# A change to a kernel

A Trainium2 kernel in raw Bass. Each change is traced through the code before it is run; then its result is given, and at the end why.

## The inputs

From the reference program:

~~~python
D_MODEL = 1024
BATCH = 1
SEQ = 256
DEPTH = 2
HEAD_DIM = 64
NSA_HEADS = 6
NSA_KV_GROUPS = 2
NSA_REP = NSA_HEADS // NSA_KV_GROUPS
N_BRANCH = 3
CMP_LEN = 32
CMP_STRIDE = 16
CMP_HIDDEN = 2 * HEAD_DIM
SEL_BLOCK = 64
SEL_TOP_N = 16
WINDOW = 512
NSA_Q_BLOCK = 32
MLA_HEADS = 5
MLA_Q_RANK = 256
MLA_KV_RANK = 128
MLA_NOPE_DIM = 64
MLA_ROPE_DIM = 32
MLA_V_DIM = 64
ATTN_Q_BLOCK = 128
RET_HEADS = 5
RET_CHUNK = 128
ROPE_THETA = 500000.0
PARTIAL_ROPE_DIM = HEAD_DIM // 4
RET_THETA = 10000.0
D_FF = 4 * D_MODEL
NORM_EPS = 1e-6
NEG_INF = -1e30
FORCE_SCORE = 1e9
NSA_Q_W = NSA_HEADS * HEAD_DIM
NSA_KV_W = NSA_KV_GROUPS * HEAD_DIM
NSA_GATE_W = NSA_HEADS * N_BRANCH
MLA_OUT_W = MLA_HEADS * MLA_V_DIM
RET_W = RET_HEADS * HEAD_DIM
MIX_WIDTH = NSA_Q_W + MLA_OUT_W + RET_W
IN_SIZES = (NSA_Q_W, NSA_KV_W, NSA_KV_W, NSA_KV_W, NSA_KV_W, NSA_KV_W, NSA_KV_W, NSA_GATE_W,
            MLA_Q_RANK, MLA_KV_RANK, MLA_ROPE_DIM, RET_W, RET_W, RET_W, RET_W)
CONV_K = 3
def setup_inputs(seed=0):
    out = dict(first_inputs(seed))
    for name, value in second_inputs(seed + 1).items():
        if name != "x":
            out[name + "_2"] = value
    return out
def setup_inputs(seed=0):
    import zlib
    import numpy as np
    out = dict(_drawn_inputs(seed))
    spreads = {}
    factors = {'cmp_pos_k': 8.0,
     'mla_q_norm': 8.0,
     'mla_kv_norm': 8.0,
     'ret_gn_gain': 6.011,
     'pool_scale_2': 3.314,
     'q_norm_w_2': 8.0,
     'k_norm_w_2': 8.0}
    for name, (base, spread) in spreads.items():
        noise = np.random.default_rng([zlib.crc32(name.encode()), seed]).standard_normal(out[name].shape)
        drawn = base * np.exp(spread * noise) if base else spread * noise
        out[name] = __import__('jax').numpy.asarray(drawn.astype(out[name].dtype))
    for name, factor in factors.items():
        out[name] = (out[name] * factor).astype(out[name].dtype)
    return out
~~~

## The kernel

This version passes the check below. Parts that the changes do not touch are left out, as marked.

~~~python
import concourse.bass as bass
from concourse import mybir
from contextlib import ExitStack
import numpy as np
F32 = mybir.dt.float32
I32 = mybir.dt.int32
F32R = mybir.dt.float32r
ALU = mybir.AluOpType
ACT = mybir.ActivationFunctionType
AX = mybir.AxisListType
P = 128
D = 1024
S = 256
TT = S // P
KC = D // P
LAYERS = 2
HD = 64
NSA_HEADS, REP, N_BRANCH = 6, 3, 3
CMP_LEN, CMP_STRIDE = 32, 16
N_CMP = (S - CMP_LEN) // CMP_STRIDE + 1
NP16 = 16
MLA_HEADS, MLA_Q, MLA_PE = 5, 96, 32
RET_HEADS = 5
D_FF1 = 4096
F1 = D_FF1 // P
ATTN_HEADS = 8
D_FF2 = 2816
F2 = D_FF2 // P
GATES = 3 * KC
EPS = 1e-6
NEG = -1e30
GELU_C = 0.7978845608028654
TILE = 2048
RING = 4
UNIT = TILE // 2
SPLIT = 4
assert KC * 256 == TILE
UNITS1 = ["q0", "q1", "q2", "ks", "kw", "kc", "vc", "cq0", "cq1", "ckv", "kpe", "rqa", "rqb", "rka", "rkb", "r4"]
ROPED1 = ["q0", "q1", "q2", "ks", "kw", "kc", "kpe", "rqa", "rqb", "rka", "rkb", "r4"]
UNITS2 = [f"q{b}" for b in range(4)] + [f"k{b}" for b in range(4)]
LATER2 = ["pa", "pb", "cua", "cub", "cba", "cbb", "cca", "ccb"]
MIXERS = ["P", "C", "A"]
VS, VW, GT, RV, RG = 0, 128, 256, 274, 594
TM1 = 914
TM_W = [256, 256, 256, TM1 - 768]
N_ADA, ADA_UP = 24, 10
def _up_tiles():
# ... lines 48 to 205 left out
N_CONST = _place(CONSTS, [("ident", 128), ("rotp", 128), ("rotm", 128), ("rotr", 128), ("half", 128), ("ones", 128),
# ... lines 207 to 214 left out
def constants():
# ... lines 216 to 232 left out
    put("ones", np.ones((P, P), np.float32))
# ... lines 234 to 260 left out
def trn_kernel(nc, consts, vec1, vec2, once, pos, xin, stream, out):
    ctx = ExitStack()
    with ctx:
        def sb(name, shape, dt=F32):
            return ctx.enter_context(nc.sbuf_tensor(name, shape, dt))
# ... lines 266 to 269 left out
        cst = sb("cst", [P, N_CONST])
        v1all = sb("v1all", [P, LAYERS, N_V1])
        v1 = sb("v1", [P, N_V1])
        v2all = sb("v2all", [P, LAYERS, N_V2])
        v2 = sb("v2", [P, N_V2])
        onc = sb("onc", [P, N_ONCE])
        trig = sb("trig", [P, 2, 4, S])
        ring = sb("ring", [P, RING, TILE])
        x = sb("x", [P, KC, S])
        wH = sb("wH", [P, SPLIT, UNIT], F32R)
        wL = sb("wL", [P, SPLIT, UNIT], F32R)
        h_at = nc.sbuf_base
        hH = sb("hH", [P, KC, S], F32R)
        hL = sb("hL", [P, KC, S], F32R)
# ... lines 284 to 286 left out
        region = sb("region", [P, F1 * S * 2])
# ... lines 288 to 292 left out
        nv = sb("nv", [P, 2, S])
        ny = sb("ny", [P, 2, S])
        nt2 = sb("nt2", [P, 2, S])
        rstd2 = sb("rstd2", [P, 2, S])
        nt, rstd = nt2[:, 0, :], rstd2[:, 0, :]
        tcs = sb("tcs", [P, 2, S])
        tss = sb("tss", [P, 2, S])
# ... lines 300 to 321 left out
        hid = piece(2, 32)
        gel = piece(3, 64)
        kcT = piece(NP16)
        grep = piece(2, 96)
        vbd = piece(384)
        pc = piece(192)
        pcT = piece(S)
        cst12 = piece(3, 12)
        gate = piece(TT, 18)
        gnst = piece(6, 10)
        cursor[0] = 0
        qk2 = piece(8, S)
        vv = piece(TT, 512)
        ya = piece(TT, 512)
        up_ = piece(2, 16 + S)
        sw = piece(4, 16 + S)
        yc = piece(2, S)
        cu = piece(2, S)
        cb = piece(2, S)
        cv = piece(2, 2 + S)
        cursor[0] = 0
        cursor[0] = 2048
        merged = piece(4, S)
        y1H = rounded("y1H", BIG + 8192, 4)
        y1L = rounded("y1L", BIG + 9216, 4)
        y2H = rounded("y2H", BIG + 0, 4)
        y2L = rounded("y2L", BIG + 1024, 4)
        modall = sb("modall", [P, LAYERS, 48])
        mod = sb("mod", [P, 48])
        mods = sb("mods", [P, 3, KC])
        adac = sb("adac", [P, 48])
        cb2 = onc[:, KC:KC + D]
        sm = sb("sm", [P, 2, 384])
        pr = sb("pr", [P, 2, 384])
        prT = sb("prT", [P, 2, 384])
        latsq3 = pr[:, :, :].rearrange("p a b -> p (a b)").rearrange("p (c s) -> p c s", c=3)
        nmax = sb("nmax", [P, NH1, 2])
        psumv = sb("psumv", [P, NH1, 2])
        coef = sb("coef", [P, NH1, 2])
        ada_t = big[:, 0:4, :].rearrange("p c s -> p (c s)")
        flat = lambda v: v.rearrange("p c s -> p (c s)")
        decayed = [flat(sq_h[:, 0:4, :])[:, 640:1024], flat(big[:, 6:8, :])[:, 0:384]]
        gn_squares = flat(sq_h[:, 0:3, :])[:, 0:640]
        sq2 = big[:, 8:16, :]
        raw = big[:, 0:16, :]
        mixed = big[:, 16:24, :].rearrange("p a s -> p (a s)").rearrange("p (t f) -> p t f", t=TT)
        fk = [big[:, 16 + 2 * j:18 + 2 * j, :].rearrange("p a s -> p (a s)")[:, 0:480]
              .rearrange("p (m g n) -> p m g n", m=16, g=2) for j in range(2)]
        xk = [big[:, 20 + 2 * j:22 + 2 * j, :] for j in range(2)]
        cqn = big[:, 3:6, :]
        acc = [bank(f"acc{i}") for i in range(BANKS)]
        ps_s = [bank(f"ps_s{i}") for i in range(2)]
        ps_t = bank("ps_t")
        ps_o = bank("ps_o")
        def C(name, rows=P):
            at, w = CONSTS[name]
            return cst[0:rows, at:at + w]
        def V1(name, i=None):
            at, w = VEC1[name]
            return v1[:, at:at + w] if i is None else v1[:, at + i:at + i + 1]
        def V2(name, i=None):
            at, w = VEC2[name]
            return v2[:, at:at + w] if i is None else v2[:, at + i:at + i + 1]
        decay = C("decay").rearrange("p (h s) -> p h s", h=RET_HEADS)
        invc = C("invc").rearrange("p (b s) -> p b s", b=2)
        inputs_in = sem("inputs_in")
        got = [sem(f"got{i}") for i in range(RING)]
        acc_full = sem("acc_full")
        acc_drained = [sem(f"acc_drained{i}") for i in range(BANKS)]
        x_ready = sem("x_ready")
        vec_ready = sem("vec_ready")
        trig_arg = sem("trig_arg")
        trig_ready = sem("trig_ready")
        sq_ready = sem("sq_ready")
        y_ready = sem("y_ready")
# ... lines 397 to 427 left out
        gn_y = sem("gn_y")
# ... lines 429 to 477 left out
        r4 = [nv[:, 0, :], nv[:, 1, :], ny[:, 0, :], ny[:, 1, :]]
# ... lines 479 to 527 left out
        def _(pe):
# ... lines 529 to 594 left out
            def sum_squares(name, base):
                sq = sq_in if name == "ss2" else sq_h
                a = open_acc(name)
                for c in range(KC):
                    if c % 2 == 0:
                        pe.wait_ge(sq_ready, base + c // 2 + 1)
                    last = pe.matmul(a[:, 0:S], C("ones"), sq[:, c, :], start=c == 0, stop=c == KC - 1)
# ... lines 602 to 608 left out
            def attention(head, n, base, filler):
                L = state["layer"]
                for i in range(n + 2):
# ... lines 612 to 617 left out
                    if 1 <= i <= n:
# ... lines 619 to 621 left out
                        for c in range(3):
                            last = pe.transpose(ps_t[:, c * P:(c + 1) * P], pr[:, j % 2, c * P:(c + 1) * P], C("ident"))
# ... lines 624 to 638 left out
            with pe.Fori(0, LAYERS) as L:
                enter(A1, L, TILES1, [0] * RING, SU1, 0)
                sum_squares("ss1", L * 8)
                def rot1(u):
                    drained(u)
                    i = UNITS1.index(u)
                    if u == "kpe":
                        rotate(u, C("rotm")[0:96, 0:96], raw[0:96, i, :], slice(0, 96))
                    else:
                        rotate(u, C("rotr" if u[0] == "r" else "rotp"), raw[:, i, :])
# ... lines 649 to 654 left out
                pe.matmul(a[:, 0:S], C("ones"), latsq3[:, 0, :], start=True, stop=False)
                pe.matmul(a[:, 0:S], C("ones"), latsq3[:, 1, :], start=False, stop=True).then_inc(acc_full, 1)
                pe.wait_ge(latsq, L * 3 + 3)
                a = open_acc("ssk")
                pe.matmul(a[:, 0:S], C("ones"), latsq3[:, 2, :], start=True, stop=True).then_inc(acc_full, 1)
# ... lines 660 to 683 left out
                def mla_rotate(hh):
                    drained(f"mq{hh}")
                    rotate(f"mq{hh}", C("rotm")[0:96, 0:96], qm[0:96, hh, :], slice(0, 96))
# ... lines 687 to 720 left out
                def compressed_transposes():
                    pe.wait_ge(pc_ready, L + 1)
                    a = open_acc("ct")
                    for t in range(TT):
                        last = pe.transpose(a[0:96, t * P:(t + 1) * P], pc[:, 96 * t:96 * t + 96], C("ident"))
# ... lines 726 to 769 left out
                for c in range(KC):
                    a = open_acc(f"mt{c}")
                    for t in range(TT):
                        last = pe.transpose(a[:, t * P:(t + 1) * P], mixed[:, t, c * P:(c + 1) * P], C("ident"))
# ... lines 774 to 784 left out
            with pe.Fori(0, LAYERS) as L:
                enter(A2, L, TILES2, VISITS2, SU2, LO2)
                sum_squares("ss1", L * 8 + Q2)
                for i, u in enumerate(STEPS2):
# ... lines 789 to 792 left out
                    if i in SQUARES_AT:
# ... lines 794 to 796 left out
                        pe.matmul(a[:, :], C("half"), sq2[:, 2 * b:2 * b + 2, :], start=True, stop=True).then_inc(acc_full, 1)
                    if i in ROTATE_AT:
# ... lines 799 to 801 left out
                        pe.matmul(a[:, :], C("rotp"), qk2[:, 2 * b:2 * b + 2, :], start=True, stop=True).then_inc(acc_full, 1)
# ... lines 803 to 815 left out
                for c in range(4):
                    a = open_acc(f"yt{c}")
                    for t in range(TT):
                        last = pe.transpose(a[:, t * P:(t + 1) * P], ya[:, t, c * P:(c + 1) * P], C("ident"))
# ... lines 820 to 823 left out
                for n in range(KC):
                    wh, wl = blocks(next_unit())
                    for name, first, k in (("P", 0, 2), ("C", 2, 2), ("A", 4, 4)):
# ... lines 827 to 842 left out
        def _(act):
            act.dma_start(v1all[:], vec1).then_inc(inputs_in, 16)
            act.dma_start(onc[:], once).then_inc(inputs_in, 16)
            act.dma_start(nv[:].bitcast(I32), pos).then_inc(inputs_in, 16)
# ... lines 847 to 853 left out
            act.activation(ada_t, cb2, ACT.Tanh, scale=0.5).then_inc(ctanh, 1)
            own = [0]
            def link(ins):
                own[0] += 1
                ins.then_inc(act_step, 1)
                act.wait_ge(act_step, own[0])
# ... lines 860 to 862 left out
            def full(tn, name, L):
                act.wait_ge(acc_full, tn.full(name, L))
                return psum_of(tn, name)
            def take(tn, name, L, dst, rows=slice(0, P), n=S, func=ACT.Copy, **kw):
                a = full(tn, name, L)
                act.activation(dst, a[rows, 0:n], func, **kw).then_inc(acc_drained[tn.bank(name)], 1)
            def square_pair(i, sq):
                act.activation(sq[:, 2 * i:2 * i + 2, :], x[:, 2 * i:2 * i + 2, :], ACT.Square).then_inc(sq_ready, 1)
            def round_h(count):
                for c in range(KC):
                    act.wait_ge(h_pre, count + (c + 1))
                    act.activation(hH[:, c, :], tmp4[c % 4], ACT.Copy).then_inc(hh_ready, 1)
            def out_and_norm(first_unit, x_count, tn, L):
                for n in range(KC):
                    feed(first_unit + n + 1 + SPLIT)
                    if n % 2 == 1:
                        act.wait_ge(x_ready, x_count + (n + 1))
                        square_pair(n // 2, sq_in)
                estimate(tn, "ss2", L, 0)
            fed = {}
            def feed_layer(tn, tiles, units, lo_base, visits, L):
                fed.update(tn=tn, tiles=tiles, units=units, visits=visits, L=L, next=0)
            def feed(count):
                tn, L = fed["tn"], fed["L"]
                for u in range(fed["next"], min(count, len(fed["units"]))):
                    t, half, _ = fed["units"][u]
                    slot = t % RING
                    if half == 0:
                        n = len([v for v in range(len(fed["tiles"])) if v % RING == slot])
                        act.wait_ge(got[slot], L * (16 * n) + 16 * (fed["visits"][slot] + t // RING + 1))
                    if u >= SPLIT:
                        act.wait_ge(acc_full, tn.full(fed["units"][u - SPLIT][2], L))
                    act.activation(wH[:, u % SPLIT, :], ring[:, slot, half * UNIT:(half + 1) * UNIT], ACT.Copy)\
                        .then_inc(hi_ready, 1)
# ... lines 897 to 903 stand in the diff
                for name in steps:
                    if "." not in name and int(name[2:]) % 2 == 1:
                        n = int(name[2:])
                        act.wait_ge(x_ready, x_count + (n + 1))
                        square_pair(n // 2, sq_h)
                    if name in release:
                        feed(release[name] + 1 + SPLIT)
            def attention(n, base, L, extra):
                for i in range(n + 1):
                    if i < n:
                        act.wait_ge(nmax_ready, L * n + (base + i + 1))
                        act.activation(pr[:, i % 2, 0:P], sm[:, i % 2, 0:P], ACT.Exp,
                                       bias=nmax[:, i, 0:1], accum_out=psumv[:, i, 0:1])
                        act.activation(pr[:, i % 2, P:3 * P], sm[:, i % 2, P:3 * P], ACT.Exp,
                                       bias=nmax[:, i, 1:2], accum_out=psumv[:, i, 1:2]).then_inc(p_ready, 1)
                    if i >= 1:
                        act.wait_ge(pt_full, L * n + (base + i))
                        act.activation(prT[:, (i - 1) % 2, :], ps_t[:, 0:3 * P], ACT.Copy).then_inc(pt_copied, 1)
                    extra(i)
            with act.Fori(0, LAYERS) as L:
                act.wait_ge(vec_ready, L + 1)
                feed_layer(A1, TILES1, SU1, 0, [0] * RING, L)
                feed(2)
                estimate(A1, "ss1", L, 0)
                round_h(L * (2 * KC))
                feed(SPLIT)
                for i, u in enumerate(UNITS1):
                    take(A1, u, L, raw[:, i, :])
                    if u in ("cq0", "cq1", "ckv"):
                        k = ("cq0", "cq1", "ckv").index(u)
                        act.wait_ge(acc_drained[A1.bank(u)], A1.drained(u, L))
                        act.activation(latsq3[:, k, :], raw[:, i, :], ACT.Square).then_inc(latsq, 1)
                    feed(i + 1 + SPLIT)
                estimate(A1, "ssq", L, 0)
                estimate(A1, "ssk", L, 1)
                for j in range(4):
                    for t in range(TT):
                        take(A1, f"tm{j}{t}", L, tokm[:, t, 256 * j:256 * j + TM_W[j]], n=TM_W[j])
                    feed(min(16 + 2 * (j + 1) + SPLIT, 24))
                act.wait_ge(acc_drained[A1.bank("tm11")], A1.drained("tm11", L))
                act.activation(gate, tokm[:, :, GT:GT + 18], ACT.Exp, scale=-1.0).then_inc(gexp, 1)
                def behind(i):
                    if i == 3:
                        act.wait_ge(ge, L * 2 + 1)
                        act.activation(gel[:, 1, 0:60], gel[:, 1, 0:60], ACT.Exp, scale=-2.0 * GELU_C).then_inc(ge, 1)
                    if i == 7:
                        act.wait_ge(csub, L + 1)
                        act.activation(pc[:], pc[:], ACT.Exp).then_inc(cexp, 1)
                    if i == 8:
                        act.activation(rgx_(), tokm[:, :, RG:RG + 320], ACT.Tanh, scale=0.5).then_inc(gexp, 1)
                    for name in behind1(i) + [n for n in behind1(i - 1) if n[:2] == "ro" and n[:3] != "rot"]:
                        n = int(name[-1]) if name[-1].isdigit() else None
                        if name[:3] == "hid":
                            take(A1, name, L, gel[:, 0, 30 * (name == "hidv"):30 * (name == "hidv") + 30], n=30)
                        elif name[:2] == "mq":
                            take(A1, name, L, qm[0:96, n, :], rows=slice(0, 96))
                        elif name[:2] == "mk":
                            take(A1, name, L, km[0:64, n, :], rows=slice(0, 64))
                        elif name[:2] == "mv":
                            take(A1, name, L, vm[:, n, :], n=320)
                        elif name == "ct":
                            take(A1, name, L, pcT[0:96, :], rows=slice(0, 96))
                        elif name[:2] == "ro" and name[:3] != "rot" and name in behind1(i - 1):
                            a = full(A1, name, L)
                            act.activation(ro_(n), a[:, 0:2 * HD].rearrange("p (t d) -> p t d", t=TT), ACT.Copy)\
                                .then_inc(acc_drained[A1.bank(name)], 1)
                    if i == 16:
                        act.wait_ge(gn_v, L + 1)
                        link(act.activation(gnst[:, 3, :], gnst[:, 2, :], ACT.Ln))
                        act.activation(gnst[:, 3, :], gnst[:, 3, :], ACT.Exp, scale=-0.5).then_inc(gn_y, 1)
                attention(NH1, 0, L, behind)
                feed(24 + SPLIT // 2)
                for c in range(KC):
                    a = full(A1, f"mt{c}", L)
                    act.activation(hH[:, c, :], a[:, 0:S], ACT.Copy).then_inc(tH_ready, 1)
                feed(24 + SPLIT)
                out_and_norm(24, L * (2 * KC), A1, L)
                round_h(L * (2 * KC) + KC)
                for n in range(F1):
                    a = full(A1, f"up{n}", L)
                    if n >= 4:
                        act.wait_ge(a_ready, L * F1 + (n - 3))
                    act.activation(r4[n % 4], a[:, 0:S], ACT.Relu).then_inc(acc_drained[A1.bank(f"up{n}")], 1)
                    act.wait_ge(acc_drained[A1.bank(f"up{n}")], A1.drained(f"up{n}", L))
                    act.activation(tmp4[n % 4], r4[n % 4], ACT.Square).then_inc(up_squared, 1)
                    act.wait_ge(up_squared, L * F1 + (n + 1))
                    act.activation(aH[:, n, :], tmp4[n % 4], ACT.Copy).then_inc(aH_ready, 1)
                    feed(32 + n + 1 + SPLIT)
                down_squares(down_steps(F1), L * (2 * KC) + KC)
                end_layer()
            estimate(AF, "ssf", 0, 0)
            for i in range(4):
                act.wait_ge(x_ready, LAYERS * 2 * KC + 2 * i + 2)
                square_pair(i, sq_h)
            end_layer()
            with act.Fori(0, LAYERS) as L:
                act.wait_ge(vec_ready, L + (LAYERS + 1))
                feed_layer(A2, TILES2, SU2, LO2, VISITS2, L)
                feed(2)
                estimate(A2, "ss1", L, 0)
                round_h(L * (2 * KC) + H2)
                feed(SPLIT)
                act.wait_ge(pad_ready, L + 1)
                for i, u in enumerate(STEPS2):
                    if u in UNITS2:
                        take(A2, u, L, raw[:, i, :])
                        if i % 2 == 1:
                            for k in (i - 1, i):
                                act.wait_ge(acc_drained[A2.bank(UNITS2[k])], A2.drained(UNITS2[k], L))
                            act.activation(sq2[:, i - 1:i + 1, :], raw[:, i - 1:i + 1, :], ACT.Square).then_inc(raw2_sq, 1)
                    elif u in ("v0", "v1"):
                        for t in range(TT):
                            take(A2, f"{u}{t}", L, vv[:, t, 256 * int(u[1]):256 * int(u[1]) + 256])
                    elif u[:2] != "cc":
                        k = LATER2.index(u)
                        take(A2, u, L, up_[:, k, 16:16 + S] if k < 2 else (cu if k < 4 else cb)[:, k % 2, :])
                    feed(units_before(i + 1) + SPLIT)
                    if i in SQUARES_AT:
                        name = f"ssp{SQUARES_AT[i]}"
                        act.wait_ge(acc_drained[A2.bank(name)], A2.drained(name, L))
                        link(act.activation(ny[:], nv[:], ACT.Ln))
                        act.activation(ny[:], ny[:], ACT.Exp, scale=-0.5).then_inc(y_ready, 1)
                for b in range(2):
                    a = full(A2, f"pw{b}", L)
                    act.activation(y1H[:, b, :], a[:, 0:S], ACT.Identity, scale=V2("pscale", b)).then_inc(ypH_ready, 1)
                for b in range(2):
                    act.wait_ge(ycf_ready, L * 2 + (b + 1))
                    act.activation(y1H[:, 2 + b, :], yc[:, b, :], ACT.Copy).then_inc(ycH_ready, 1)
                def gates(i):
                    for n in gates_at(i):
                        take(A2, f"g{n}", L, big[:, n, :], func=ACT.Tanh, scale=0.5)
                        feed(20 + n + 1 + SPLIT)
                attention(NH2, LAYERS * NH1, L, gates)
                gates(NH2 + 1)
                for c in range(4):
                    a = full(A2, f"yt{c}", L)
                    act.activation(y2H[:, c, :], a[:, 0:S], ACT.Copy).then_inc(tH_ready, 1)
                for n in range(KC):
                    feed(44 + n + 1 + SPLIT)
                    act.wait_ge(mg_ready, L * KC + (n + 1))
                    act.activation(hH[:, n, :], merged[:, n % 4, :], ACT.Copy).then_inc(mgH_ready, 1)
                out_and_norm(52, L * (2 * KC) + X2, A2, L)
                round_h(L * (2 * KC) + (H2 + KC))
                for n in range(F2):
                    a = full(A2, f"gt{n}", L)
                    if n >= 4:
                        act.wait_ge(a2_ready, L * F2 + (n - 3))
                    act.activation(r4[n % 4], a[:, 0:S], ACT.Tanh, scale=0.5).then_inc(tanh_ready, 1)
                    feed(60 + 2 * n + 1 + SPLIT)
                    act.wait_ge(aT_ready, L * F2 + (n + 1))
                    act.activation(aH[:, n, :], pair2[n % 2], ACT.Copy).then_inc(a2H_ready, 1)
                    feed(60 + 2 * n + 2 + SPLIT)
                down_squares(down_steps(F2), L * (2 * KC) + (X2 + KC))
                end_layer()
        @block.vector
        def _(dve):
            own = [0]
            def link(ins):
                own[0] += 1
                ins.then_inc(dve_step, 1)
                dve.wait_ge(dve_step, own[0])
            def end_layer():
                dve.sem_clear(dve_step)
                own[0] = 0
            turn_of_rope = [0]
            TTN, TSC, STT = nc.vector.tensor_tensor, nc.vector.tensor_scalar, nc.vector.scalar_tensor_tensor
            dve.wait_ge(inputs_in, 16 * 5)
            posf, ang, k, r = big[:, 0:2, :], big[:, 2:6, :], big[:, 6:10, :], big[:, 10:14, :]
            link(nc.vector.tensor_copy(posf, nv[:].bitcast(I32)))
            iat = CONSTS["inv"][0]
            for j in range(4):
                last = TSC(ang[:, j, :], posf[:, j // 3, :], cst[:, iat + j:iat + j + 1], None, ALU.mult)
                link(last)
            magic = 12582912.0
            turn = 2.0 * np.pi
            c1 = 6.28125
            c2 = float(np.float32(turn - c1))
            c3 = float(np.float32(turn - c1 - np.float64(np.float32(turn - c1))))
            link(TSC(k, ang, float(1.0 / turn), None, ALU.mult))
            link(TSC(k, k, magic, None, ALU.add))
            link(TSC(k, k, magic, None, ALU.subtract))
            link(STT(r, k, -c1, ang, ALU.mult, ALU.add))
            link(STT(r, k, -c2, r, ALU.mult, ALU.add))
            link(STT(r, k, -c3, r, ALU.mult, ALU.add))
            lim = 3.1415925
            TSC(trig[:, 1, :, :], r, lim, -lim, ALU.min, ALU.max).then_inc(trig_arg, 1)
            link(STT(k, r, -1.0, r, ALU.mult, ALU.max))
            TSC(trig[:, 0, :, :], k, -1.0, float(np.pi / 2), ALU.mult, ALU.add).then_inc(trig_arg, 1)
            dve.wait_ge(ctanh, 1)
# ... lines 1093 to 1109 left out
            def feed(count):
                for u in range(fed["next"], min(count, len(fed["units"]))):
                    t, half, _ = fed["units"][u]
                    dve.wait_ge(hi_ready, fed["L"] * len(fed["units"]) + (fed["lo_base"] + u + 1))
                    TTN(wL[:, u % SPLIT, :], ring[:, t % RING, half * UNIT:(half + 1) * UNIT],
                        wH[:, u % SPLIT, :].bitcast(F32), ALU.subtract).then_inc(lo_ready, 1)
                    fed["next"] = u + 1
                    kind, j = fed["tiles"][min(t + 1, len(fed["tiles"]) - 1)] if half else fed["tiles"][t - 1]
                    if kind == "ada":
                        ada(j, 1 - half, fed["L"])
# ... lines 1120 to 1132 left out
            def last_product(steps, units, turns, L, evac):
                release = {name: u for u, (_, _, name) in enumerate(units) if name.startswith("dn")}
                for name in steps:
                    if "." not in name:
                        evac(int(name[2:]))
                    if name in release:
                        feed(release[name] + 1 + SPLIT)
            def mean_square(tn, name, L, i, n):
                a = full(tn, name, L)
                TSC(nv[:, i, :], a[:, 0:S], 1.0 / n, EPS, ALU.mult, ALU.add).then_inc(acc_drained[tn.bank(name)], 1)
            def refine(i, count, v=None, y=None, t=None, dst=None):
                v = nv[:, i, :] if v is None else v
                y = ny[:, i, :] if y is None else y
                t = nt if t is None else t
                dst = rstd if dst is None else dst
                link(TTN(t, y, y, ALU.mult))
                link(STT(t, v, -0.5, t, ALU.mult, ALU.mult))
                link(STT(dst, t, 1.5, y, ALU.add, ALU.mult))
            def rope(tn, name, L, src, tab, outs, signal, rows=slice(0, P)):
                turn_of_rope[0] ^= 1
                tc, ts = tcs[:, turn_of_rope[0], :], tss[:, turn_of_rope[0], :]
                TTN(tc[rows, :], src, trig[rows, 0, tab, :], ALU.mult)
                a = full(tn, "rot_" + name, L)
                TTN(ts[rows, :], a[rows, 0:S], trig[rows, 1, tab, :], ALU.mult)\
                    .then_inc(acc_drained[tn.bank("rot_" + name)], 1)
                dve.wait_ge(acc_drained[tn.bank("rot_" + name)], tn.drained("rot_" + name, L))
                for dst, part in outs:
                    last = TTN(dst, tc[part, :], ts[part, :], ALU.add)
                last.then_inc(signal, 1)
            def scores(i, n, base, L, scale):
                if i >= 2:
                    dve.wait_ge(p_ready, L * n + (base + i - 1))
                dve.wait_ge(s_full, L * n + (base + i + 1))
                STT(sm[:, i % 2, :], ps_s[i % 2][:, 0:384], scale, C("mask"), ALU.mult, ALU.add).then_inc(s_drained, 1)
                dve.wait_ge(s_drained, L * n + (base + i + 3))
                nc.vector.tensor_reduce(nmax[:, i, 0:1], sm[:, i % 2, 0:P], AX.X, ALU.max, negate=True)
                nc.vector.tensor_reduce(nmax[:, i, 1:2], sm[:, i % 2, P:3 * P], AX.X, ALU.max, negate=True)\
                    .then_inc(nmax_ready, 1)
            with dve.Fori(0, LAYERS) as L:
                own[0] = 0
                nc.vector.tensor_copy(v1[:], v1all[:, L, :]).then_inc(vec_ready, 1)
                dve.wait_ge(vec_ready, L + 1)
                feed_layer(TILES1, SU1, 0, L)
                mean_square(A1, "ss1", L, 0, D)
                feed(2)
                dve.wait_ge(y_ready, L * Y1 + 1)
                refine(0, None)
                norm_out(lambda c: V1("ln1", c), None, L * (2 * KC))
                feed(SPLIT)
                def rope1_block(u):
                    i = UNITS1.index(u)
                    dve.wait_ge(acc_drained[A1.bank(u)], A1.drained(u, L))
                    allr = slice(0, P)
                    if u == "kpe":
                        rope(A1, u, L, raw[64:96, i, :], 1, [(km[64:96, 0, :], slice(64, 96))], rope_ready, slice(64, 96))
                        dve.wait_ge(rope_ready, L * 17 + 7)
                        nc.vector.tensor_copy(km[64:96, 1:5, :], km[64:96, 0:1, :].to_broadcast([32, 4, S]))\
                            .then_inc(km_ready, 1)
                    elif u == "kc":
                        rope(A1, u, L, raw[:, i, :], 0, [(nt, allr)], rope_ready)
                        dve.wait_ge(rope_ready, L * 17 + 6)
                        shifted(nt, 0)
                    elif u == "r4":
                        rope(A1, u, L, raw[:, i, :], 2, [(rope1[0:64, 9, :], slice(0, 64)), (rope1[0:64, 10, :], slice(64, 128))],
                             rope_ready)
                    else:
                        rope(A1, u, L, raw[:, i, :], 2 if u[0] == "r" else 0, [(rope1[:, ROPE1[u], :], allr)], rope_ready)
                def shifted(src, j):
                    cp = nc.vector.tensor_copy
                    cp(xk[j][0:64, 0, :], src[0:64, :])
                    cp(xk[j][64:128, 1, 0:S - 1], src[64:128, 1:S])
                    cp(xk[j][64:128, 0, 0:S - 1], src[0:64, 1:S])
                    link(cp(xk[j][0:64, 1, :], src[64:128, :]))
                    for g in range(2):
                        part = fk[j][:, :, g, :]
                        a0 = xk[j][:, g, 0:240].rearrange("p (n m two) -> p m two n", m=8, two=2)[:, :, 0, :]
                        a1 = xk[j][:, g, 16:256].rearrange("p (n m two) -> p m two n", m=8, two=2)[:, :, 0, :]
                        pos_ = V1("posk" if j == 0 else "posv")
                        TTN(part[:, 0:8, :], a0, pos_[:, 0:8].unsqueeze(2).to_broadcast([P, 8, N_CMP]), ALU.add)
                        last = TTN(part[:, 8:16, :], a1, pos_[:, 8:16].unsqueeze(2).to_broadcast([P, 8, N_CMP]), ALU.add)
                    last.then_inc(f_ready, 1)
                for i, u in enumerate(UNITS1):
# ... lines 1215 to 1219 left out
                    feed(i + 1 + SPLIT)
                mean_square(A1, "ssq", L, 0, 256)
                mean_square(A1, "ssk", L, 1, 128)
                dve.wait_ge(y_ready, L * Y1 + 2)
# ... lines 1224 to 1226 left out
                dve.wait_ge(y_ready, L * Y1 + 3)
                refine(1, None)
                STT(cqn[:, 2, :], raw[:, 9, :], V1("kvn", 0), rstd, ALU.mult, ALU.mult).then_inc(lat_ready, 1)
                feed(min(16 + 2 + SPLIT, 24))
                rope1_block("r4")
                shifted(vraw, 1)
                for j in range(4):
                    feed(min(16 + 2 * (j + 1) + SPLIT, 24))
# ... lines 1235 to 1302 left out
                def mask_values():
                    a = full(A1, "vbd", L)
                    TTN(vbd[0:96, :].rearrange("p (h d) -> p h d", h=NSA_HEADS),
                        a[0:96, 0:384].rearrange("p (h d) -> p h d", h=NSA_HEADS),
                        C("bmask", 96).unsqueeze(2).to_broadcast([96, NSA_HEADS, HD]), ALU.mult).then_inc(vbd_ready, 1)
# ... lines 1308 to 1311 left out
                def compressed_softmax():
                    split = lambda v: v.rearrange("p (t g n) -> p g t n", t=TT, g=2)
                    for g in range(2):
                        a = full(A1, f"cs{g}", L)
                        STT(split(pc)[:, g, :, :], a[:, 0:96].rearrange("p (t n) -> p t n", t=TT), HD ** -0.5,
                            split(C("cmask"))[:, g, :, :], ALU.mult, ALU.add).then_inc(acc_drained[A1.bank(f"cs{g}")], 1)
# ... lines 1318 to 1320 left out
                def compressed_weights():
                    dve.wait_ge(cexp, L + 1)
                    link(TTN(pc[:], pc[:], C("ckeep"), ALU.mult))
# ... lines 1324 to 1357 left out
                def group_norm(i):
                    if i == 14:
                        dve.wait_ge(acc_drained[A1.bank(f"ro{RET_HEADS - 1}")], A1.drained(f"ro{RET_HEADS - 1}", L))
                        link(nc.vector.tensor_reduce(gnst[:, 0, :], o10, AX.X, ALU.add))
                        link(TSC(gnst[:, 1, :], gnst[:, 0, :], 1.0 / HD, None, ALU.mult))
                    if i == 14:
                        link(TTN(o10, o10, bg(gnst[:, 1, :]), ALU.subtract))
                        link(TTN(s10, o10, o10, ALU.mult))
                    if i == 15:
                        link(nc.vector.tensor_reduce(gnst[:, 4, :], s10, AX.X, ALU.add))
                        TSC(gnst[:, 2, :], gnst[:, 4, :], 1.0 / HD, EPS, ALU.mult, ALU.add).then_inc(gn_v, 1)
# ... lines 1369 to 1373 left out
                    if i == 17:
                        dve.wait_ge(gn_y, L + 1)
                        refine(0, None, gnst[:, 2, :], gnst[:, 3, :], gnst[:, 4, :], gnst[:, 5, :])
                        link(TTN(o10, o10, bg(gnst[:, 5, :]), ALU.mult))
# ... lines 1378 to 1380 left out
                for i in range(NH1 + 2):
# ... lines 1382 to 1386 left out
                    if i == NH1:
                        feed(24 + SPLIT // 2)
# ... lines 1389 to 1394 left out
                feed(24 + SPLIT)
                for n in range(KC):
# ... lines 1397 to 1400 left out
                    feed(24 + n + 1 + SPLIT)
                mean_square(A1, "ss2", L, 0, D)
                dve.wait_ge(y_ready, L * Y1 + 4)
                refine(0, None)
                norm_out(lambda c: V1("ln2", c), None, L * (2 * KC) + KC)
                for n in range(F1):
                    dve.wait_ge(aH_ready, L * F1 + (n + 1))
                    rest_of(aL[:, n, :], tmp4[n % 4], aH[:, n, :]).then_inc(a_ready, 1)
                    feed(32 + n + 1 + SPLIT)
                def evac(n):
                    a = full(A1, f"dn{n}", L)
                    TTN(x[:, n, :], a[:, 0:S], x[:, n, :], ALU.add).then_inc(x_ready, 1)
                    dve.wait_ge(x_ready, L * (2 * KC) + (KC + n + 1))
                    dve.sem_inc(acc_drained[A1.bank(f"dn{n}")], 1)
                last_product(down_steps(F1), SU1, A1, L, evac)
                dve.wait_ge(ada_dve, L * (2 * N_ADA) + 2 * N_ADA)
                nc.vector.tensor_copy(modall[:, L, :], adac[:])
                end_layer()
            mean_square(AF, "ssf", 0, 0, D)
            dve.wait_ge(y_ready, YF + 1)
            refine(0, None)
            for c in range(KC):
                STT(x[:, c, :], x[:, c, :], onc[:, c:c + 1], rstd, ALU.mult, ALU.mult).then_inc(x_ready, 1)
            dve.wait_ge(x_ready, X2)
            end_layer()
            with dve.Fori(0, LAYERS) as L:
                own[0] = 0
                nc.vector.tensor_copy(v2[:], v2all[:, L, :]).then_inc(vec_ready, 1)
                dve.wait_ge(vec_ready, L + (LAYERS + 1))
                feed_layer(TILES2, SU2, LO2, L)
                nc.vector.memset(up_[:, :, 0:16], 0.0)
                nc.vector.memset(sw[:, :, 0:16], 0.0)
                nc.vector.memset(cv[:, :, 0:2], 0.0).then_inc(pad_ready, 1)
                link(STT(mod[:], modall[:, L, :], 0.5, V2("bada"), ALU.mult, ALU.add))
                link(STT(mods[:, 0, :], mod[:, 8:16], 1.0, V2("n1"), ALU.add, ALU.mult))
                link(STT(mods[:, 1, :], mod[:, 32:40], 1.0, V2("n2"), ALU.add, ALU.mult))
                link(TSC(mods[:, 2, :], mod[:, 16:24], 0.5, None, ALU.mult))
                mean_square(A2, "ss1", L, 0, D)
                feed(2)
                dve.wait_ge(y_ready, L * Y2N + (Y2 + 1))
                refine(0, None)
                norm_out(lambda c: mods[:, 0, c:c + 1], lambda c: mod[:, c:c + 1], L * (2 * KC) + H2)
                feed(SPLIT)
                pair = lambda v: v.unsqueeze(1).to_broadcast([P, 2, S])
                for i, u in enumerate(STEPS2):
                    if i in SQUARES_AT:
                        name = f"ssp{SQUARES_AT[i]}"
                        a = full(A2, name, L)
                        TSC(nv[:], a[:, :].rearrange("p (a s) -> p a s", s=S), 1.0 / HD, EPS, ALU.mult, ALU.add)\
                            .then_inc(acc_drained[A2.bank(name)], 1)
                    if i in REFINE_AT:
                        b = REFINE_AT[i]
                        dve.wait_ge(y_ready, L * Y2N + (Y2 + 2 + b))
                        refine(0, None, nv[:], ny[:], nt2[:], rstd2[:])
                        STT(qk2[:, 2 * b:2 * b + 2, :], raw[:, 2 * b:2 * b + 2, :], V2("qn" if b < 2 else "kn", 0), rstd2[:],
                            ALU.mult, ALU.mult).then_inc(qn2_ready, 1)
                    if i in ROTATE_AT:
                        b = ROTATE_AT[i]
                        dve.wait_ge(qn2_ready, L * 4 + (b + 1))
                        if b >= 1:
                            dve.wait_ge(qk2_ready, L * 4 + b)
                        TTN(tcs[:], qk2[:, 2 * b:2 * b + 2, :], pair(trig[:, 0, 3, :]), ALU.mult)
                        name = f"rotp{b}"
                        a = full(A2, name, L)
                        TTN(tss[:], a[:, :].rearrange("p (a s) -> p a s", s=S), pair(trig[:, 1, 3, :]), ALU.mult)\
                            .then_inc(acc_drained[A2.bank(name)], 1)
                        dve.wait_ge(acc_drained[A2.bank(name)], A2.drained(name, L))
                        TTN(qk2[:, 2 * b:2 * b + 2, :], tcs[:], tss[:], ALU.add).then_inc(qk2_ready, 1)
                    if u[:2] == "cc":
                        b = LATER2.index(u) % 2
                        for other in ("cu", "cb"):
                            dve.wait_ge(acc_drained[A2.bank(other + "ab"[b])], A2.drained(other + "ab"[b], L))
                        dve.wait_ge(qk2_ready, L * 4 + 4)
                        a = full(A2, u, L)
                        TTN(cv[:, b, 2:2 + S], a[:, 0:S], cu[:, b, :], ALU.mult).then_inc(acc_drained[A2.bank(u)], 1)
                        dve.wait_ge(acc_drained[A2.bank(u)], A2.drained(u, L))
# ... lines 1477 to 1480 left out
                    feed(units_before(i + 1) + SPLIT)
# ... lines 1482 to 1495 left out
                def gates(i):
                    for n in gates_at(i):
                        feed(20 + n + 1 + SPLIT)
# ... lines 1499 to 1512 left out
                for n in range(KC + 2):
                    if n < KC:
# ... lines 1515 to 1522 left out
                        feed(44 + n + 1 + SPLIT)
# ... lines 1524 to 1526 left out
                for n in range(KC):
# ... lines 1528 to 1531 left out
                    feed(52 + n + 1 + SPLIT)
                mean_square(A2, "ss2", L, 0, D)
                dve.wait_ge(y_ready, L * Y2N + (Y2 + 6))
                refine(0, None)
                norm_out(lambda c: mods[:, 1, c:c + 1], lambda c: mod[:, 24 + c:25 + c], L * (2 * KC) + (H2 + KC))
                for n in range(F2):
# ... lines 1538 to 1541 left out
                    feed(60 + 2 * n + 1 + SPLIT)
# ... lines 1543 to 1547 left out
                    feed(60 + 2 * n + 2 + SPLIT)
# ... lines 1549 to 1560 left out
            def link(ins):
                own[0] += 1
                ins.then_inc(pool_step, 1)
                pool.wait_ge(pool_step, own[0])
# ... lines 1565 to 1708 left out
~~~

## The check

Each version is built for the chip and then run in the instruction-level simulator with its race detector on. The run must end, and the outputs must be finite and agree with the reference within bounds. A version can fail by a data race, a semaphore race, a deadlock, NaN or inf, wrong values, a read of memory that it has not written, or a refusal by the build. The simulator fills memory that was never written with NaN and refuses most reads of bytes that still belong to an earlier tile.

## Change 1, to the kernel above

~~~diff
--- before.py
+++ after.py
@@ -897,7 +897,7 @@
                     fed["next"] = u + 1
             def estimate(tn, name, L, i):
                 act.wait_ge(acc_drained[tn.bank(name)], tn.drained(name, L))
-                link(act.activation(ny[:, i, :], nv[:, i, :], ACT.Ln))
+                link(act.activation(ny[:, i, :], nv[:, i, :], ACT.Abs_reciprocal_sqrt))
                 act.activation(ny[:, i, :], ny[:, i, :], ACT.Exp, scale=-0.5).then_inc(y_ready, 1)
             def down_squares(steps, x_count):
                 release = {name: u for u, (_, _, name) in enumerate(fed["units"]) if name.startswith("dn")}
~~~

### Trace

1. The diff has one hunk with one changed line, inside the ScalarE helper `estimate`. The first activation's function goes from `ACT.Ln` to `ACT.Abs_reciprocal_sqrt`. Its source `nv[:, i, :]`, destination `ny[:, i, :]`, the `link` around it and the following `ACT.Exp` with `scale=-0.5` keep their text. Semaphores named are `acc_drained[...]`, `act_step` and `y_ready`. No PSUM bank, shape or index changes.

2. Is the order around the changed instruction still closed? VectorE writes `nv[:, i, :]` in `mean_square` and increments `acc_drained[tn.bank(name)]` on that same instruction. ScalarE waits for `tn.drained(name, L)` before reading. `link` attaches `act_step` to the first activation and waits for `own[0]`, so Exp reads a completed `ny`. Exp increments `y_ready`, and VectorE waits on it, for example `L * Y1 + 1`, before `refine`. Counts are one per call as before, so no wait loses its increment and no new access is unordered.

3. Are the operands legal? Both tensors are F32 in SBUF, `[128, 256]` slices, with no bias tensor and the default scale. ACTIVATE takes SBUF operands of this kind. The Trainium skill does not name `Abs_reciprocal_sqrt`. Its page "ScalarE: Activation LUTs" says `Rsqrt` and `Reciprocal` have accuracy issues, which is a statement about values, and this is another enum member. Whether the builder or simulator has the member cannot be read here; a small refusal risk stays. That page also says the back end places a table load before each activation that needs one, so changing sets costs time only.

4. What did the two activations compute? With v = `nv`, Ln gives ln(v), then Exp with scale -0.5 gives exp(-0.5 ln v) = v^-0.5. That is the starting value for one Newton step.

5. What do they compute now? The first gives r = |v|^-0.5. The second is still applied and gives y0 = exp(-0.5 r). This is not an inverse square root; it equals r only at r about 0.703, v about 2.02.

6. Can `refine` absorb the error? Its lines are `t = y*y`, `t = (v * -0.5) * t`, `dst = (t + 1.5) * y`, one step only, with no loop.
   - v = 0.1: r = 3.162, y0 = 0.206, result about 0.31, against 3.162.
   - v = 1: r = 1, y0 = 0.6065, y0² = 0.368, result 0.6065 × (1.5 - 0.184) = 0.798, against 1.
   - v = 2: y0 = 0.702, result about 0.707, right by coincidence.
   - v = 4: y0 = 0.779, y0² = 0.607, result 0.779 × 0.287 = 0.223, against 0.5.
   - v = 10: y0 = 0.854, result about -1.84, against 0.316, so the sign flips.
   The step does not recover the value outside a narrow range around 2.

7. Where does it land? First trip, L = 0: `estimate(A1, "ss1", L, 0)` feeds `refine(0, None)` and `norm_out`, so every projection input is scaled wrongly. Then `ssq` and `ssk` scale the MLA latents, and `ss2` scales the FFN input, which passes through Relu and Square, so a factor 0.8 becomes 0.64 there. Last trip L = 1 repeats this. `ssf` scales `x` itself by `rstd`, and the second stack uses `ss1` and `ss2` again. The per-head `ssp` squares use their own inline `ACT.Ln` and `ACT.Exp`, so those remain right, as does the group norm with `gnst`. They cannot undo the rest, since the residual additions mix wrongly scaled branches with `x`.

8. Can it turn non-finite? For v > 0 the first result is finite, and v includes `EPS` = 1e-6, so r is at most 1000 and Exp gives a tiny or zero value, with no infinity. y0 stays below 1. For large v the result is about -v/2 and h grows as v^1.5; with the squared Relu this could grow across four layers and overflow if the residual mean square reaches tens. The drawn magnitudes of `x` and the weights are not printed, so this is possible but not shown. With v around 1 the values stay finite.

9. Weighing: ordering, counts and memory are unchanged. The composition exp(-0.5 · v^-0.5) is certain on every schedule and exceeds what one Newton step corrects. The forecast is finite wrong values, with overflow as the main alternative and a refusal of the function behind it.

Verdict before the run: it gives wrong values (chance of passing: 2 in 100).

### Result

The version produced NaN or inf.

~~~text
NonfiniteError: dt.float32@region_set+9216:[[16384, 128], [914, 2], [1, 18]]_acted has 2549 nonfinite elements, 55.31684027777778%
~~~

## Trying a fix

Steps 5 and 6 found the uncorrected exp(-0.5·r); step 8 named overflow. The message's 914 = `TM1`, 2 = `TT` and 18 match `tokm[:, :, GT:GT+18]`; 2549 of 128 × 2 × 18 = 4608 is its 55.3%. Oversized projections likely overflow that `ACT.Exp` with `scale=-1.0`.

~~~diff
--- before.py
+++ after.py
@@ -898,6 +898,5 @@
             def estimate(tn, name, L, i):
                 act.wait_ge(acc_drained[tn.bank(name)], tn.drained(name, L))
-                link(act.activation(ny[:, i, :], nv[:, i, :], ACT.Abs_reciprocal_sqrt))
-                act.activation(ny[:, i, :], ny[:, i, :], ACT.Exp, scale=-0.5).then_inc(y_ready, 1)
+                act.activation(ny[:, i, :], nv[:, i, :], ACT.Abs_reciprocal_sqrt).then_inc(y_ready, 1)
             def down_squares(steps, x_count):
                 release = {name: u for u, (_, _, name) in enumerate(fed["units"]) if name.startswith("dn")}
~~~

The single activation now writes v^-0.5 itself, the start that `refine` expects, and still signals `y_ready` once per call. No ScalarE instruction rereads `ny` here, so `link` has nothing to order, and `own[0]` is counted only for the links that remain. Small risks are the accuracy of the function, which one Newton step tightens, and a left-out `end_layer` that relies on a link in the final norm, where none remains. Chance of passing: 88 in 100.

The patched version passed the check.

The run bears out that the seed was at fault: with one `ACT.Abs_reciprocal_sqrt` signalling `y_ready`, the check passes, though the patched version was not run on a chip. The patch cures the fault and keeps the new function, giving up only the old Exp and its `link`. The risk over the left-out `end_layer` did not show. The allocation of `tokm` is left out too, so the view in the message is matched to the gate line by its steps and counts alone, and neither the logits nor the trip is printed. The inline `ssp` and `gnst` pairs still start from `ACT.Ln` and need no mending.

## Why change 1 failed

The deciding rule is arithmetic from the code: `scale=-0.5` before an exponential yields an inverse square root only of a logarithm. `ACT.Ln` supplied that before the change, which kept the gate logits in range. The Trainium skill's "ScalarE: Activation LUTs" page gives ACTIVATE as `func(scale * in + bias)`, so a chip whose tables hold the new function would compute the same wrong scale and be harmed. The failing version was not run on a chip.

The trace in hindsight. Steps 4 to 6 reach the faulty composition, and their sample values recount correctly except the last: at v = 10 the result is about -1.83, not -1.84, which changes nothing. Step 7 follows the bad scale through the projections, `ssq`, `ssk`, `ss2` and `ssf`, but never visits the gate line `act.activation(gate, tokm[:, :, GT:GT + 18], ACT.Exp, scale=-1.0)`.

Step 8 then looks for overflow only in `estimate` itself and in growth across four layers through the squared Relu. It adds "With v around 1 the values stay finite", and step 9 ranks finite values first, which the run refutes. Nothing printed puts v near 1, and step 8 itself says the magnitudes are not printed. The gate's Exp subtracts no maximum, so it needs only a logit below about -88.7, far less than fp32 overflow through products. Listing every Exp downstream would have shown it; the attention Exps carry `bias=nmax`, this one does not. Whether that threshold is reached depends on input magnitudes that are not printed, so the choice between non-finite and wrong values was less certain than the fault. The growth that step 8 describes may itself have carried the logits there, since the message does not tell the trip.

To carry over. When an activation function in a chain is replaced, recompute the whole composition. If a normaliser's scale becomes wrong, check each downstream Exp that subtracts no maximum for fp32 overflow before forecasting finite values.
